# A change to a kernel

A Trainium2 kernel in Tile. Each change is traced through the code before it is run; then its result is given, and at the end why.

## The inputs

From the reference program:

~~~python
D_MODEL = 2048
BATCH = 1
SEQ = 256
DEPTH = 2
N_MIXERS = 2
N_ATTN_LAYERS = (DEPTH + N_MIXERS - 1) // N_MIXERS
N_RNN_LAYERS = DEPTH // N_MIXERS
GRID_W = 64
ROPE_THETA = 10000.0
HEAD_DIM = 128
N_Q_HEADS = D_MODEL // HEAD_DIM
N_KV_HEADS = 4
GQA_GROUP = N_Q_HEADS // N_KV_HEADS
Q_BLOCK = 128
ROPE_AXIS_DIM = HEAD_DIM // 2
ROPE_FREQS = ROPE_AXIS_DIM // 2
QKV_DIM = (N_Q_HEADS + 2 * N_KV_HEADS) * HEAD_DIM
D_RNN = D_MODEL
RNN_BLOCK_W = 256
RNN_BLOCKS = D_RNN // RNN_BLOCK_W
CONV_W = 4
CONV_LEFT = 2
CONV_RIGHT = CONV_W - 1 - CONV_LEFT
LRU_C = 8.0
D_FF = -(-8 * D_MODEL // (3 * 256)) * 256
EPS = 1e-6
kernel_name = "hybrid_axial_gqa_rglru_encoder"
_drawn_inputs = setup_inputs
def setup_inputs(seed: int = 0) -> dict:
    key = jax.random.key(seed)
    ks = jax.random.split(key, 24)
    f32 = jnp.float32
    def nrm(k, shape, fan_in):
        return jax.random.normal(k, shape, f32) * (fan_in ** -0.5)
    def small(k, shape, scale=0.01):
        return jax.random.normal(k, shape, f32) * scale
    u = jax.random.uniform(ks[15], (N_RNN_LAYERS, 2, D_RNN), f32, minval=0.9, maxval=0.999)
    s_lam = u ** (1.0 / LRU_C)
    rnn_lambda = jnp.log(s_lam) - jnp.log1p(-s_lam)
    return {
        "x": jax.random.normal(ks[0], (BATCH, SEQ, D_MODEL), f32),
        "norm_mix": 1.0 + small(ks[1], (DEPTH, D_MODEL), 0.02),
        "norm_ffn": 1.0 + small(ks[2], (DEPTH, D_MODEL), 0.02),
        "attn_w_qkv": nrm(ks[3], (N_ATTN_LAYERS, D_MODEL, QKV_DIM), D_MODEL),
        "attn_q_gain": 1.0 + small(ks[4], (N_ATTN_LAYERS, HEAD_DIM), 0.02),
        "attn_k_gain": 1.0 + small(ks[5], (N_ATTN_LAYERS, HEAD_DIM), 0.02),
        "attn_w_o": nrm(ks[6], (N_ATTN_LAYERS, N_Q_HEADS * HEAD_DIM, D_MODEL), N_Q_HEADS * HEAD_DIM),
        "rnn_w_in": nrm(ks[7], (N_RNN_LAYERS, D_MODEL, 2 * D_RNN), D_MODEL),
        "rnn_conv_w": nrm(ks[8], (N_RNN_LAYERS, CONV_W, D_RNN), CONV_W),
        "rnn_conv_b": small(ks[9], (N_RNN_LAYERS, D_RNN)),
        "rnn_w_a": nrm(ks[10], (N_RNN_LAYERS, 2, RNN_BLOCKS, RNN_BLOCK_W, RNN_BLOCK_W), RNN_BLOCK_W),
        "rnn_b_a": small(ks[11], (N_RNN_LAYERS, 2, D_RNN)),
        "rnn_w_i": nrm(ks[12], (N_RNN_LAYERS, 2, RNN_BLOCKS, RNN_BLOCK_W, RNN_BLOCK_W), RNN_BLOCK_W),
        "rnn_b_i": small(ks[13], (N_RNN_LAYERS, 2, D_RNN)),
        "rnn_lambda": rnn_lambda,
        "rnn_w_out": nrm(ks[14], (N_RNN_LAYERS, D_RNN, D_MODEL), D_RNN),
        "ffn_w_gate": nrm(ks[16], (DEPTH, D_MODEL, D_FF), D_MODEL),
        "ffn_w_up": nrm(ks[17], (DEPTH, D_MODEL, D_FF), D_MODEL),
        "ffn_w_down": nrm(ks[18], (DEPTH, D_FF, D_MODEL), D_FF),
    }
def setup_inputs(seed=0):
    import zlib
    import numpy as np
    out = dict(_drawn_inputs(seed))
    spreads = {}
    factors = {'norm_mix': 3.765,
     'norm_ffn': 2.669,
     'attn_q_gain': 8.0,
     'attn_k_gain': 8.0,
     'rnn_b_a': 44.938,
     'rnn_b_i': 32.626,
     'rnn_conv_b': 3.228}
    for name, (base, spread) in spreads.items():
        noise = np.random.default_rng([zlib.crc32(name.encode()), seed]).standard_normal(out[name].shape)
        drawn = base * np.exp(spread * noise) if base else spread * noise
        out[name] = __import__('jax').numpy.asarray(drawn.astype(out[name].dtype))
    for name, factor in factors.items():
        out[name] = (out[name] * factor).astype(out[name].dtype)
    return out
~~~

## The kernel

This version passes the check below.

~~~python
from contextlib import ExitStack
from functools import partial
import numpy as np
import concourse.bacc as bacc
import concourse.bass as bass
import concourse.tile as tile
from concourse import mybir
from concourse._compat import with_exitstack
from concourse.bass_utils import run_bass_kernel_spmd
F32 = mybir.dt.float32
F32R = mybir.dt.float32r
AF = mybir.ActivationFunctionType
ALU = mybir.AluOpType
AX = mybir.AxisListType
P = 128
S = 256
D = 2048
KT = D // P
NQ = 16
NKV = 4
GROUP = NQ // NKV
NBLK = 8
DFF = 5632
PARTS = [16, 14, 14]
HALF = 8
CHUNK = HALF * P
WIDE = 512
NW = D // WIDE
COMMON = {"nsq", "ssq", "nm", "nr", "rsq_s"}
EPS = 1e-6
LRU_C = 8.0
GRID_W = 64
WARM = 11
FIRST = 17
NORM = 9
TURN = 8
SPREAD = 22
KEYS = (24, 26, 30, 36)
VALUE = 21
USUAL = (17, 22, 17, 7)
LATE = ((10, 23, 15, 13), (5, 15, 17, 9))
GATE_BUFS = 4
WHEN = (18, 25, 32, 39, 42, 46, 50, 54, 58, 60, 62, 64, 66, 70, 74)
WHEN_LAST = (5, 9, 13, 17, 19, 20, 21, 24, 24, 25, 26, 27, 33, 39, 39)
PK = {}
_o = 0
for _n, _w in (
    ("norm_mix", 32), ("gains", 2), ("norm_ffn", 32), ("conv_w", 64), ("conv_b", 16),
    ("b_a", 32), ("b_i", 32), ("lam", 32),
):
    PK[_n] = _o
    _o += _w
PKW = _o
PK0 = 34
AXES = [64 * a + 32 * h + f for h in range(2) for a in range(2) for f in range(32)]
@with_exitstack
def trunk(ctx, tc, w, out):
    nc = tc.nc
    act, dve, pool, pe, sync = nc.scalar, nc.vector, nc.gpsimd, nc.tensor, nc.sync
    cst = ctx.enter_context(tc.tile_pool(name="cst", bufs=1))
    wp = ctx.enter_context(tc.tile_pool(name="wp", bufs=3))
    xp = ctx.enter_context(tc.tile_pool(name="xp", bufs=16))
    tp = ctx.enter_context(tc.tile_pool(name="tp", bufs=2))
    scope = [tp]
    ps_a = ctx.enter_context(tc.tile_pool(name="ps_a", bufs=4, space=bass.MemoryType.PSUM))
    ps_m = ctx.enter_context(tc.tile_pool(name="ps_m", bufs=4, space=bass.MemoryType.PSUM))
    uid = [0]
    def nm(s):
        uid[0] += 1
        return f"{s}_{uid[0]}"
    def tmp(tag, shape=(P, S), dt=F32, bufs=2):
        pl = tp if tag in COMMON else scope[-1]
        return pl.tile(list(shape), dt, tag=tag, name=nm(tag), bufs=bufs)
    newest = {}
    def follow(i, j):
        tc.add_manual_dep(
            i.ins, j.ins.name,
            mybir.DependencyInfo(mybir.DependencyClass.NoSync, mybir.DependencyReason.DATA),
            reason="order",
        )
    def load_half(src, pieces=1, then=None):
        raw = wp.tile([P, CHUNK], F32, tag="raw", name=nm("raw"), bufs=5)
        hi = wp.tile([P, CHUNK], F32R, tag="hi", name=nm("hi"), bufs=5)
        lo = wp.tile([P, CHUNK], F32R, tag="lo", name=nm("lo"), bufs=5)
        newest["load"] = sync.dma_start(out=raw.rearrange("p (a b) -> p a b", a=src.shape[1]), in_=src)
        for i in range(pieces):
            sl = slice(i * CHUNK // pieces, (i + 1) * CHUNK // pieces)
            if i == pieces - 1 and then:
                then()
            newest["cast"] = act.copy(hi[:, sl], raw[:, sl])
            dve.tensor_tensor(lo[:, sl], raw[:, sl], hi[:, sl].bitcast(F32), ALU.subtract)
        return hi, lo
    def halves(src):
        return [src[:, a : a + HALF, :] for a in range(0, KT, HALF)]
    def pairs(src):
        return [src[c] for c in range(src.shape[0])]
    def out_order(src):
        groups = [pairs(src[g]) for g in range(NW)]
        return groups[0][:-1] + groups[1][:-1] + groups[0][-1:] + groups[1][-1:] + sum(groups[2:], [])
    def ffn_order(l):
        at = np.cumsum([0] + PARTS) // 2
        units = [pairs(w[f"w_gu{l}"][i]) for i in range(at[-1])]
        seq = units[: at[1]]
        for p in range(len(PARTS)):
            more = units[at[p + 1] : at[p + 2]] if p + 1 < len(PARTS) else []
            seq += more[:1] + [pairs(w[f"w_down{l}_{p}"][g]) for g in range(NW)] + more[1:]
        return sum(seq, [])
    order = [w["w_k"][i] for i in range(2 * KT // 4)]
    order += sum((halves(w["w_qv"][h % 20]) for h in range(NQ, NQ + 20)), [])
    order += out_order(w["w_o"]) + ffn_order(0)
    for b in range(-1, NBLK):
        xin = range(2 * b + 2, 2 * b + 4) if b + 1 < NBLK else []
        yin = range(KT + 2 * b, KT + 2 * b + 2) if b >= 0 else []
        both = [halves(w["w_in"][c]) for c in (*xin, *yin)]
        order += sum(zip(*both), ()) if b < 0 else sum(both, [])
    order += out_order(w["w_out"]) + ffn_order(1)
    taken = [0]
    def half():
        n = taken[0]
        taken[0] += 1
        if n == 0:
            return load_half(order[n], 2, partial(load_x, 0, 4))
        if n < KT // 2 and n % 2 == 0:
            load_x(2 * n, 4)
        if n == KT // 2 - 2:
            load_tables()
        if n == KT // 2:
            follow(sync.dma_start(out=x_tm, in_=w["xt"]), newest["load"])
        if KT // 2 < n < KT // 2 + 3:
            token_squares(n - KT // 2 - 1)
        return load_half(order[n])
    def narrow():
        hi, lo = half()
        return [(hi[:, i * P : (i + 1) * P], lo[:, i * P : (i + 1) * P]) for i in range(HALF)]
    clock = [0]
    waiting = []
    def later(delay, fn):
        waiting.append((clock[0] + delay, fn))
    def step():
        clock[0] += 1
        due = [i for i, (t, _) in enumerate(waiting) if t <= clock[0]]
        if due:
            waiting.pop(due[0])[1]()
    def flush():
        while waiting:
            waiting.pop(0)[1]()
    def new_acc():
        return ps_a.tile([P, 2 * S], F32, tag="acc", name=nm("acc"))
    TURNED = ((0, 0), (0, 1), (1, 1), (1, 0))
    def blocks(acc, wt, xs, k0, total=KT):
        for i in range(0, len(wt), 2):
            last = k0 + i + 2 == total
            for n, (j, part) in enumerate(TURNED):
                k, w, stop = k0 + i + j, wt[i + j][part], last and n == 3
                if part:
                    pe.matmul(acc[:, S:], w, xs[k][:, :S], start=False, stop=stop)
                else:
                    pe.matmul(acc, w, xs[k], start=(k == 0), stop=stop)
                if n % 2:
                    step()
    def project(xs):
        acc = new_acc()
        for k0 in range(0, len(xs), HALF):
            blocks(acc, narrow(), xs, k0, len(xs))
        return acc
    def three(o, hi, lo, x, start, stop):
        pe.matmul(o, hi, x[:, :S], start=start, stop=False)
        pe.matmul(o, hi, x[:, S:], start=False, stop=False)
        pe.matmul(o, lo, x[:, :S], start=False, stop=stop)
    def project_sums(xs, n):
        banks = [new_acc() for _ in range(n)]
        for k0 in range(0, KT, HALF):
            for bank in banks:
                for k, (hi, lo) in enumerate(narrow(), k0):
                    three(bank[:, :S], hi, lo, xs[k], k == 0, k == KT - 1)
                    step()
        return [(bank[:, :S], bank[:, S:]) for bank in banks]
    def wide(accs, xs, k0, total):
        hi, lo = half()
        for j in range(CHUNK // WIDE):
            k = k0 + j
            wh, wl = (t[:, j * WIDE : (j + 1) * WIDE] for t in (hi, lo))
            for a in range(2):
                xh, xl = xs[k][:, a * P : (a + 1) * P], xs[k][:, S + a * P : S + (a + 1) * P]
                pe.matmul(accs[a], xh, wh, start=k == 0, stop=False)
                pe.matmul(accs[a], xl, wh, start=False, stop=False)
                step()
                pe.matmul(accs[a], xh, wl, start=False, stop=k == total - 1)
                step()
    def wide_project(xs, total):
        accs = [new_acc() for _ in range(2)]
        for k0 in range(0, total, 2):
            wide(accs, xs, k0, total)
        return accs
    def add_residual(g, accs, norm):
        for a in range(2):
            o = x_tm[:, a, g * WIDE : (g + 1) * WIDE]
            dve.tensor_tensor(o, o, accs[a], ALU.add)
        if norm is not None:
            norm.add(g)
    def output(xs, ready, norm, close):
        front = [[new_acc() for _ in range(2)] for _ in range(2)]
        for accs in front:
            for k0 in range(0, ready, 2):
                wide(accs, xs, k0, KT)
        flush()
        close()
        for g in range(NW):
            if g < 2:
                wide(front[g], xs, ready, KT)
            add_residual(g, front[g] if g < 2 else wide_project(xs, KT), norm)
        norm.finish()
    def evac(acc, tag):
        t = tmp(tag, bufs=3 if tag == "hy" else 2)
        act.copy(t, acc[:, S:])
        dve.tensor_tensor(t, acc[:, :S], t, ALU.add)
        return t
    def split(dst, src):
        dve.tensor_copy(dst[:, :S], src)
        dve.tensor_tensor(dst[:, S:], src, dst[:, :S].bitcast(F32), ALU.subtract)
    x_tm = cst.tile([P, 2, D], F32, tag="x", name="x")
    ident = cst.tile([P, P], F32, tag="ident", name="ident")
    pk = cst.tile([P, PKW], F32, tag="pk", name="pk")
    at = ctx.enter_context(ExitStack())
    ap = at.enter_context(tc.tile_pool(name="ap", bufs=2))
    scope.append(ap)
    xq = [ap.tile([P, 4, S], F32, tag=f"xq{k}", name=f"xq{k}", bufs=1) for k in range(KT // 4)]
    cn = ap.tile([P, 2 * S], F32, tag="cn", name="cn", bufs=1)
    ones = cst.tile([P, P], F32, tag="ones", name="ones")
    act.dma_start(out=pk[:, :PK0], in_=w["pk"][:, :PK0])
    pool.memset(ones, 1.0)
    idle = ps_m.tile([P, P], F32, tag="pm", name=nm("pm"))
    for i in range(WARM):
        pe.matmul(idle, ones, ones, start=True, stop=True)
    rope_c, rope_s = cn[:, :S], cn[:, S:]
    def col(name, i):
        o = PK[name] + i
        return pk[:, o : o + 1]
    class Norm:
        def __init__(self, gname, gofs):
            self.g = (gname, gofs)
            self.xs = []
            self.ss = tmp("ssq", (P, 2, NW))
        def scale(self, src):
            k = len(self.xs)
            g = col(self.g[0], self.g[1] + k)
            t = xp.tile([P, 2 * S], F32R, tag="xg", name=nm("xg"), bufs=16)
            act.activation(t[:, :S], src, AF.Copy, scale=g)
            dve.scalar_tensor_tensor(t[:, S:], src, g, t[:, :S].bitcast(F32), ALU.mult, ALU.subtract)
            self.xs.append(t)
        def square(self, g, a):
            sq = tmp("nsq", (P, WIDE))
            o = x_tm[:, a, g * WIDE : (g + 1) * WIDE]
            return act.activation(sq, o, AF.Square, accum_out=self.ss[:, a, g : g + 1])
        def add(self, g):
            later(TURN, partial(self.turn, g))
            for a in range(2):
                self.square(g, a)
        def turn(self, g):
            for i in range(2):
                pst = ps_m.tile([P, 2, S], F32, tag="pm", name=nm("pm"))
                for j in range(2):
                    c = g * WIDE + (2 * i + j) * P
                    for a in range(2):
                        pe.transpose(pst[:, j, a * P : (a + 1) * P], x_tm[:, a, c : c + P], ident)
                for j in range(2):
                    self.scale(pst[:, j, :])
        def mean(self):
            ms = tmp("nm", (P, 2))
            dve.tensor_reduce(ms, self.ss, AX.X, ALU.add)
            return ms
        def finish(self):
            ms = self.mean()
            dve.tensor_scalar(ms, ms, 1.0 / D, EPS, ALU.mult, ALU.add)
            self.r = rsqrt(ms, "nr")
        def spread(self):
            dg, pst = tmp("dg", bufs=1), ps_m.tile([P, 2 * S], F32, tag="pm", name=nm("pm"))
            for a in range(2):
                sl = slice(a * P, a * P + P)
                dve.tensor_scalar(dg[:, sl], ident, self.r[:, a : a + 1], None, ALU.mult)
                pe.matmul(pst[:, sl], ones, dg[:, sl], start=True, stop=True)
            self.row = tmp("row", bufs=1)
            act.copy(self.row, pst[:, :S])
    def rsqrt(v, tag):
        shape = v.shape
        r = tmp(tag, shape)
        t = tmp("rsq_t" if shape[1] == S else "rsq_s", shape)
        table_act(t, v, AF.Ln)
        table_act(r, t, AF.Exp, scale=-0.5)
        dve.tensor_tensor(t, v, r, ALU.mult)
        dve.scalar_tensor_tensor(t, t, -0.5, r, ALU.mult, ALU.mult)
        dve.scalar_tensor_tensor(r, t, 1.5, r, ALU.add, ALU.mult)
        return r
    prev = [None]
    def table_op(i):
        if prev[0] is not None:
            follow(i, prev[0])
        prev[0] = i
    def table_act(*a, **k):
        table_op(act.activation(*a, **k))
    def ln_exp_tables():
        table_op(act.preload_act_table_set("natural_log_exp_and_others"))
    ln_exp_tables()
    n0 = Norm("norm_mix", 0)
    def load_x(k0, n):
        a = k0 % 4
        sync.dma_start(out=xq[k0 // 4][:, a : a + n, :], in_=w["x"][:, k0 : k0 + n, :])
        for k in range(n):
            n0.scale(xq[k0 // 4][:, a + k, :])
    eb = ap.tile([P, S], F32, tag="eb", name="eb", bufs=1)
    ebt = ap.tile([P, 2], F32, tag="ebt", name="ebt", bufs=1)
    gq = ap.tile([P, 1], F32, tag="gq", name="gq", bufs=1)
    rope = []
    r_t = []
    def token_squares(a):
        for g in range(NW):
            follow(n0.square(g, a), newest["cast"])
    def load_tables():
        sync.dma_start(out=cn, in_=w["cn"][:, : 2 * S])
        sync.dma_start(out=ident, in_=w["cn"][:, 2 * S :])
        dve.tensor_scalar(gq, col("gains", 0), float(P) ** -0.5, None, ALU.mult)
        tabs = [ap.tile([P, S], F32, tag=f"rope{k}", name=f"rope{k}", bufs=1) for k in range(2)]
        for t, src in zip(tabs, (rope_c, rope_s)):
            act.activation(t, src, AF.Copy, scale=gq)
        for src in (rope_c, rope_s):
            act.activation(src, src, AF.Copy, scale=col("gains", 1))
        rope.extend([tabs, (rope_c, rope_s)])
    def first_rms():
        ms = n0.mean()
        dve.tensor_scalar(ebt, ms, EPS / D, EPS * EPS, ALU.mult, ALU.add)
        dg = eb
        for a in range(2):
            dve.tensor_scalar(dg[:, a * P : (a + 1) * P], ident, ebt[:, a : a + 1], None, ALU.mult)
        dve.tensor_scalar(ms, ms, 1.0 / D, EPS, ALU.mult, ALU.add)
        r_t.append(rsqrt(ms, "rt0"))
        keys_values()
        pst = ps_m.tile([P, 2 * S], F32, tag="pm", name=nm("pm"))
        for a in range(2):
            sl = slice(a * P, a * P + P)
            pe.matmul(pst[:, sl], ones, dg[:, sl], start=True, stop=True)
        act.copy(eb, pst[:, :S])
    k_acc = [new_acc() for _ in range(NKV)]
    for i in range(2 * KT // 4):
        wt = narrow()
        for j in range(2):
            blocks(k_acc[2 * (i % 2) + j], wt[4 * j : 4 * j + 4], n0.xs, 4 * (i // 2))
    later(FIRST, first_rms)
    def rope_sum(y, tabs, dst, eng=pool):
        c, s = tabs
        b = tmp("hb")
        for i in range(2):
            j = 1 - i
            eng.tensor_tensor(b[64 * j : 64 * j + 64], y[64 * i : 64 * i + 64], s[64 * i : 64 * i + 64], ALU.mult)
        eng.tensor_tensor(dst, y, c, ALU.mult)
        eng.tensor_tensor(dst, dst, b, ALU.add)
    def key(h, acc):
        y = evac(acc, "hy")
        sq = tmp("hsq" if h < 2 else "hq")
        act.activation(sq, y, AF.Square)
        pair = tmp("pr", (P, 2, S)) if h % 2 == 0 else None
        kf.extend([pair[:, i, :] for i in range(2)] if pair is not None else [])
        rope_sum(y, rope[1], kf[h], dve if h < 2 else pool)
        def stage():
            pst = ps_m.tile([P, 2 * S], F32, tag="pm", name=nm("pm"))
            pe.matmul(pst[:, :S], ones, sq, start=True, stop=True)
            v = tmp("fg")
            dve.scalar_tensor_tensor(v, pst[:, :S], 1.0 / P, eb, ALU.mult, ALU.add)
            dve.tensor_tensor(kf[h], kf[h], rsqrt(v, "fu"), ALU.mult)
            split(kT[h], kf[h])
        later(KEYS[h], stage)
    kf = []
    kT, vt = [], []
    def keys_values():
        kv = [ap.tile([P, 2, 2 * S], F32R, tag=f"xq{k}", name=f"kv{k}", bufs=1) for k in range(KT // 4)]
        kT.extend(kv[h // 2][:, h % 2, :] for h in range(NKV))
        vt.extend(kv[2 + h // 2][:, h % 2, :].rearrange("p (a b d) -> p a b d", a=2, b=2) for h in range(NKV))
    for h in range(NKV):
        key(h, k_acc[h])
    def value(h, acc):
        t = evac(acc, "hy")
        def stage():
            pst = ps_m.tile([P, 2 * S], F32, tag="pm", name=nm("pm"))
            for a in range(2):
                pe.transpose(pst[:, a * P : (a + 1) * P], t[:, a * P : (a + 1) * P], ident)
            for a in range(2):
                src, r = pst[:, a * P : (a + 1) * P], r_t[0][:, a : a + 1]
                act.activation(vt[h][:, 0, a, :], src, AF.Copy, scale=r)
                dve.scalar_tensor_tensor(vt[h][:, 1, a, :], src, r, vt[h][:, 0, a, :].bitcast(F32), ALU.mult, ALU.subtract)
        later(VALUE, stage)
    for h in range(NKV):
        value(h, project(n0.xs))
    sync.dma_start(out=pk[:, PK0:], in_=w["pk"][:, PK0:])
    def attend(h, acc, dst):
        late = h >= NQ - 1
        eng = dve if late else pool
        d_sum, d_sc, d_turn, d_val = LATE[h - NQ] if h >= NQ - 2 else USUAL
        g = h // GROUP
        y = evac(acc, "hy")
        q = tmp("hq")
        rope_sum(y, rope[0], q, eng)
        qs = tmp("qs", (P, 2 * S), F32R)
        split(qs, q)
        ms = tmp("ms", (P, 2))
        def sums():
            yt = ps_m.tile([P, 2, P], F32, tag="pm", name=nm("pm"))
            for a in range(2):
                pe.transpose(yt[:, a, :], y[:, a * P : (a + 1) * P], ident)
            for a in range(2):
                act.activation(yt[:, a, :], yt[:, a, :], AF.Square, accum_out=ms[:, a : a + 1])
        def scores():
            sc = ps_m.tile([P, 2, S], F32, tag="pm", name=nm("pm"))
            for a in range(2):
                three(sc[:, a, :], qs[:, a * P : (a + 1) * P], qs[:, S + a * P : S + (a + 1) * P], kT[g], True, True)
            v = tmp("hv2", (P, 2))
            dve.scalar_tensor_tensor(v, ms, 1.0 / P, ebt, ALU.mult, ALU.add)
            f = rsqrt(v, "hf2")
            mx = tmp("mx", (P, 2))
            dve.tensor_reduce(mx, sc, AX.X, ALU.max, negate=True)
            dve.tensor_tensor(mx, mx, f, ALU.mult)
            pr = tmp("pr", (P, 2, S))
            sm = tmp("sm", (P, 2))
            for a in range(2):
                o = slice(a, a + 1)
                table_act(pr[:, a, :], sc[:, a, :], AF.Exp, bias=mx[:, o], scale=f[:, o], accum_out=sm[:, o])
            rs = tmp("rs", (P, 2))
            dve.reciprocal(rs, sm)
            for a in range(2):
                eng.tensor_scalar(pr[:, a, :], pr[:, a, :], rs[:, a : a + 1], 1.0, ALU.mult, ALU.mult)
            def turn():
                pt = ps_m.tile([P, 2, S], F32, tag="pm", name=nm("pm"))
                for b in range(2):
                    for a in range(2):
                        pe.transpose(pt[:, b, a * P : (a + 1) * P], pr[:, a, b * P : (b + 1) * P], ident)
                pT = [tmp(f"pT{b}", (P, 2 * S), F32R) for b in range(2)]
                for b in range(2):
                    act.copy(pT[b][:, :S], pt[:, b, :])
                    dve.tensor_tensor(pT[b][:, S:], pt[:, b, :], pT[b][:, :S].bitcast(F32), ALU.subtract)
                def values():
                    po = ps_m.tile([P, 2 * S], F32, tag="pm", name=nm("pm"))
                    for b in range(2):
                        three(po[:, :S], vt[g][:, 0, b, :], vt[g][:, 1, b, :], pT[b], b == 0, b == 1)
                    split(dst, po[:, :S])
                later(d_val, values)
            later(d_turn, turn)
        later(d_sum, sums)
        later(d_sc, scores)
    def act_pair():
        return xp.tile([P, 2, 2 * S], F32R, tag="act", name=nm("act"), bufs=9)
    def act_tiles(n):
        return [t[:, i, :] for t in [act_pair() for _ in range(n // 2)] for i in range(2)]
    o_t = act_tiles(NQ)
    for h in range(NQ):
        attend(h, project(n0.xs), o_t[h])
    cs = cst.tile([P, 32], F32, tag="cs", name="cs")
    ncs = cst.tile([P, 32], F32, tag="ncs", name="ncs")
    def decay_constants():
        lam = pk[:, PK["lam"] : PK["lam"] + 32]
        e, s, s2, q = (tmp(f"lr{i}", (P, 32), bufs=1) for i in range(4))
        dve.tensor_scalar(s, lam, -1.0, None, ALU.mult)
        dve.tensor_tensor(e, lam, s, ALU.max)
        table_act(e, e, AF.Exp, scale=-1.0)
        dve.tensor_scalar(s2, e, 2.0, None, ALU.add)
        dve.reciprocal(s2, s2)
        dve.tensor_tensor(e, e, s2, ALU.mult)
        dve.tensor_tensor(s2, e, e, ALU.mult)
        dve.tensor_scalar(q, s2, 2.0 / 15.0, 2.0 / 13.0, ALU.mult, ALU.add)
        for d in (11, 9, 7, 5, 3, 1):
            dve.tensor_tensor(q, q, s2, ALU.mult)
            dve.tensor_scalar(q, q, 2.0 / d, None, ALU.add)
        dve.tensor_tensor(q, q, e, ALU.mult)
        dve.scalar_tensor_tensor(q, s, 0.0, q, ALU.max, ALU.add)
        dve.tensor_scalar(cs, q, LRU_C, None, ALU.mult)
        dve.tensor_scalar(ncs, q, -LRU_C, None, ALU.mult)
    def end_attention():
        decay_constants()
        at.close()
        scope.pop()
    nf = Norm("norm_ffn", 0)
    output(o_t, KT - 2, nf, end_attention)
    def ffn(norm, nxt):
        ft = ExitStack()
        scope.append(ft.enter_context(tc.tile_pool(name="fp", bufs=2)))
        def unit():
            accs = wide_project(norm.xs, KT)
            h, t = tmp("fh", (P, 2, S)), act_pair()
            for a in range(2):
                r = norm.r[:, a : a + 1]
                sg = tmp("fs")
                table_act(sg, accs[a][:, :S], AF.Silu, scale=r)
                dve.scalar_tensor_tensor(h[:, a, :], accs[a][:, S:], r, sg, ALU.mult, ALU.mult)
            def turn():
                pst = ps_m.tile([P, 2, S], F32, tag="pm", name=nm("pm"))
                for j in range(2):
                    for a in range(2):
                        pe.transpose(pst[:, j, a * P : (a + 1) * P], h[:, a, j * P : (j + 1) * P], ident)
                act.copy(t[:, :, :S], pst)
                dve.tensor_tensor(t[:, :, S:], pst, t[:, :, :S].bitcast(F32), ALU.subtract)
            later(TURN, turn)
            return [t[:, 0, :], t[:, 1, :]]
        hid = sum((unit() for _ in range(PARTS[0] // 2)), [])
        for p in range(len(PARTS)):
            last = p == len(PARTS) - 1
            cur = hid
            hid = [] if last else unit()
            for g in range(NW):
                add_residual(g, wide_project(cur, PARTS[p]), nxt if last else None)
                if last and nxt is None:
                    sl = slice(g * WIDE, (g + 1) * WIDE)
                    for a in range(2):
                        sync.dma_start(out=out[:, a, sl], in_=x_tm[:, a, sl])
            if not last:
                hid += sum((unit() for _ in range(PARTS[p + 1] // 2 - 1)), [])
        if nxt is not None:
            nxt.finish()
        scope.pop()
        ft.close()
    nr = Norm("norm_mix", KT)
    ffn(nf, nr)
    rt = ctx.enter_context(ExitStack())
    scope.append(rt.enter_context(tc.tile_pool(name="rp", bufs=2)))
    later(SPREAD, nr.spread)
    def conv_branch(ct, bank):
        acc, run = bank
        b = tmp("cb", (P, S + 4))
        pool.memset(b[:, 0:2], 0.0)
        pool.memset(b[:, S + 2 : S + 4], 0.0)
        dve.tensor_tensor(b[:, 2 : S + 2], acc, nr.row, ALU.mult)
        xc = tmp("xc", bufs=4)
        act.activation(run, b[:, 0:S], AF.Identity, bias=col("conv_b", ct), scale=col("conv_w", ct))
        for k in range(1, 4):
            o = xc if k == 3 else run
            dve.scalar_tensor_tensor(o, b[:, k : k + S], col("conv_w", KT * k + ct), run, ALU.mult, ALU.add)
        xs = tmp("xs", (P, 2 * S), F32R, bufs=4)
        split(xs, xc)
        return xc, xs
    def gelu_branch(ct):
        acc, y = project_sums(nr.xs, 1)[0]
        if ct >= KT - 2:
            y = tmp("gl")
        dve.tensor_tensor(y, acc, nr.row, ALU.mult)
        return y
    gate_w = {}
    def load_gates(n):
        if n >= 4 * NBLK:
            return
        b, g = divmod(n, 4)
        lo = tmp("glo", (P, 4, P), F32R, bufs=GATE_BUFS)
        hi = tmp("ghi", (P, 4, P), F32R, bufs=GATE_BUFS)
        raw = tmp("graw", (P, 4, P), bufs=2)
        sync.dma_start(out=raw, in_=w["w_gates"][b, :, 4 * g : 4 * g + 4, :])
        act.copy(hi, raw)
        pool.tensor_tensor(lo, raw, hi[:].bitcast(F32), ALU.subtract)
        gate_w[n] = hi, lo
    class Block:
        def __init__(self, b):
            self.b = b
            self.eng = pool if b < NBLK - 1 else dve
            self.xcs, self.ys = [], []
            self.gate, self.th, self.hs = {}, {}, {}
        def gelu(self):
            for y in self.ys:
                table_act(y, y, AF.Gelu_apprx_tanh)
        def gates(self, g):
            b = self.b
            hi, lo = gate_w.pop(4 * b + g)
            pst = ps_m.tile([P, 2 * S], F32, tag="pm", name=nm("pm"))
            for j in range(2):
                o = pst[:, j * S : (j + 1) * S]
                for k in range(2):
                    m = 2 * k + j
                    x = self.xcs[k][1]
                    three(o, hi[:, m, :], lo[:, m, :], x, k == 0, k == 1)
            load_gates(4 * b + g + GATE_BUFS)
            for j in range(2):
                bias = col("b_a" if g < 2 else "b_i", (g % 2) * KT + 2 * b + j)
                sg = tmp(f"sg{g}")
                table_act(sg, pst[:, j * S : (j + 1) * S], AF.Sigmoid, bias=bias)
                if g >= 2:
                    pool.tensor_tensor(sg, sg, self.xcs[j][0], ALU.mult)
                else:
                    self.th[g, j] = pst[:, j * S : (j + 1) * S]
                    c = g * KT + 2 * b + j
                    table_act(self.th[g, j], sg, AF.Tanh, scale=cs[:, c : c + 1])
                self.gate[g, j] = sg
        def decay(self, d, j):
            a, th, c = self.gate[d, j], self.th[d, j], d * KT + 2 * self.b + j
            table_act(a, a, AF.Exp, scale=ncs[:, c : c + 1])
            q = tmp("sq", bufs=4)
            act.activation(q, a, AF.Square)
            dve.scalar_tensor_tensor(th, q, 1.0, th, ALU.add, ALU.mult)
        def scan(self, d, j):
            a, th = self.gate[d, j], self.th[d, j]
            table_act(th, th, AF.Sqrt)
            dve.tensor_tensor(th, th, self.gate[2 + d, j], ALU.mult)
            h = tmp("h", bufs=4)
            if d == 0:
                dve.tensor_tensor_scan(h, a, th, 0.0, ALU.mult, ALU.add)
            else:
                dve.tensor_tensor_scan(h[:, ::-1], a[:, ::-1], th[:, ::-1], 0.0, ALU.mult, ALU.add)
                self.eng.tensor_tensor(self.hs[j], self.hs[j], h, ALU.add)
            self.hs.setdefault(j, h)
        def finish(self, j):
            y = self.ys[j]
            dve.tensor_tensor(y, self.hs[j], y, ALU.mult)
            split(g_t[2 * self.b + j], y)
    g_t = act_tiles(KT)
    units = [(d, j) for j in range(2) for d in range(2)]
    blk = nxt = None
    for b in range(-1, NBLK):
        blk, nxt = nxt, Block(b + 1) if b + 1 < NBLK else None
        if blk:
            work = [partial(blk.gates, g) for g in range(4)]
            work += [partial(blk.decay, *u) for u in units]
            work += [partial(blk.scan, *u) for u in units]
            work += [blk.gelu] + [partial(blk.finish, j) for j in range(2)]
            when = WHEN if nxt else WHEN_LAST
            for t, fn in zip(when, work):
                later(t, fn)
        if nxt:
            banks = [] if blk else project_sums(nr.xs, 2)
            nxt.xcs = [
                conv_branch(2 * b + 2 + i, banks[i] if banks else project_sums(nr.xs, 1)[0]) for i in range(2)
            ]
            if not blk:
                for g in range(GATE_BUFS):
                    load_gates(g)
        if blk:
            blk.ys = [gelu_branch(2 * b + i) for i in range(2)]
    def end_recurrence():
        rt.close()
        scope.pop()
    nf = Norm("norm_ffn", KT)
    output(g_t, KT - 2, nf, end_recurrence)
    ffn(nf, None)
def _tiles(a):
    k, n = a.shape
    return np.ascontiguousarray(a.reshape(k // P, P, n // P, P).transpose(2, 1, 0, 3))
def _wide(a):
    k, n = a.shape
    return np.ascontiguousarray(a.reshape(k // (2 * P), 2, P, n // WIDE, WIDE).transpose(3, 0, 2, 1, 4))
def _feat(a):
    return a.reshape(-1, P).T
def _consts():
    f = np.float32
    nf = P // 4
    freqs = f(10000.0) ** (-np.arange(nf, dtype=f) / f(nf))
    p = np.array(AXES)
    t = np.arange(S)
    axis, half, fr = p // 64, (p % 64) // 32, freqs[p % 32]
    pos = np.where(axis[:, None] == 0, (t // GRID_W)[None, :], (t % GRID_W)[None, :]).astype(f)
    ang = pos * fr[:, None]
    sgn = np.where(half == 0, f(1.0), f(-1.0))[:, None]
    eye = np.eye(P, dtype=f)
    return np.ascontiguousarray(np.concatenate([np.cos(ang), np.sin(ang) * sgn, eye], 1).astype(f))
def kernel(**inp):
    inp = {k: np.asarray(v) for k, v in inp.items()}
    pk = np.concatenate(
        [
            _feat(inp["norm_mix"]), np.stack([inp["attn_q_gain"][0], inp["attn_k_gain"][0]], 1)[AXES],
            _feat(inp["norm_ffn"]), _feat(inp["rnn_conv_w"][0]),
            _feat(inp["rnn_conv_b"][0]), _feat(inp["rnn_b_a"][0]), _feat(inp["rnn_b_i"][0]),
            _feat(inp["rnn_lambda"][0]),
        ],
        1,
    )
    w_qkv = inp["attn_w_qkv"][0]
    heads = np.arange((NQ + NKV) * P).reshape(-1, P)[:, AXES].reshape(-1)
    w_qk, w_v = w_qkv[:, heads], w_qkv[:, (NQ + NKV) * P :]
    w_k = w_qk[:, NQ * P :].reshape(4, 4, P, 2, 2, P).transpose(0, 3, 2, 4, 1, 5)
    w_k = np.ascontiguousarray(w_k).reshape(8, P, HALF, P)
    arr = {
        "x": np.ascontiguousarray(inp["x"][0].reshape(S, KT, P).transpose(2, 1, 0)),
        "xt": np.ascontiguousarray(inp["x"][0].reshape(2, P, D).transpose(1, 0, 2)),
        "pk": np.ascontiguousarray(pk),
        "cn": _consts(),
        "w_qv": _tiles(np.concatenate([w_qk[:, : NQ * P], w_v], 1)),
        "w_k": w_k,
        "w_o": _wide(inp["attn_w_o"][0]),
        "w_in": _tiles(inp["rnn_w_in"][0]),
        "w_out": _wide(inp["rnn_w_out"][0]),
    }
    gates = np.concatenate([inp["rnn_w_a"][0], inp["rnn_w_i"][0]], 0)
    gates = gates.reshape(4, NBLK, 2, P, 2, P).transpose(1, 3, 0, 2, 4, 5)
    arr["w_gates"] = np.ascontiguousarray(gates).reshape(NBLK, P, 16, P)
    for l in range(2):
        both = np.stack([inp[f"ffn_w_{m}"][l].reshape(D, -1, S) for m in ("gate", "up")], 2)
        arr[f"w_gu{l}"] = _wide(both.reshape(D, -1))
        r0 = 0
        for p, n in enumerate(PARTS):
            arr[f"w_down{l}_{p}"] = _wide(inp["ffn_w_down"][l][r0 * P : (r0 + n) * P])
            r0 += n
    nc = bacc.Bacc("TRN2", target_bir_lowering=False, num_devices=1)
    w = {n: nc.dram_tensor(f"in_{n}_dram", a.shape, F32, kind="ExternalInput").ap() for n, a in arr.items()}
    out = nc.dram_tensor("out_0_dram", (P, 2, D), F32, kind="ExternalOutput").ap()
    with tile.TileContext(nc, schedule_with_timeline_sim=True) as tc:
        with tc.manual_schedule(engines={mybir.EngineType.PE}):
            trunk(tc, w, out)
    r = run_bass_kernel_spmd(nc, [{f"in_{n}_dram": a for n, a in arr.items()}], core_ids=[0])
    got = np.asarray(r.results[0]["out_0_dram"])
    return np.ascontiguousarray(got.transpose(1, 0, 2)).reshape(1, S, D)
~~~

## The check

Each version is built for the chip and then run in the instruction-level simulator with its race detector on. The run must end, and the outputs must be finite and agree with the reference within bounds. A version can fail by a data race, a semaphore race, a deadlock, NaN or inf, wrong values, a read of memory that it has not written, or a refusal by the build. The simulator fills memory that was never written with NaN and refuses most reads of bytes that still belong to an earlier tile. Tile gives a tile its slot at its first write; tiles of one tag take their slots in the order in which the code first writes them, while other ready work may be reordered; a deadlock over slots is found when the kernel is built. The race detector takes semaphore waits and drains, with what follows from them, as order. Queue order serves between TensorE's matmuls and transposes, except in the row-tile case below; on another engine it does not order a compute instruction's write after an earlier compute instruction's read, whatever the distance. It also counts as data races, when nothing orders them, two engines on one PSUM bank and 32-partition quadrant, reads included; two matmuls from different row tiles of one tiling mode into one bank and quadrant; and two Pool instructions in which different Q7 cores both read or both write the same 16 partitions, the cores being counted from each operand's start partition. A wait on an engine's compute instruction covers its earlier compute instructions. Most reads of SBUF or PSUM bytes last written under another tensor's name are refused, padding included.

## Change 1, to the kernel above

~~~diff
--- before.py
+++ after.py
@@ -31,14 +31,16 @@
 LRU_C = 8.0
 GRID_W = 64
 WARM = 11
-FIRST = 17
+FIRST = 20
+ONES = 18
 NORM = 9
 TURN = 8
 SPREAD = 22
-KEYS = (24, 26, 30, 36)
-VALUE = 21
-USUAL = (17, 22, 17, 7)
-LATE = ((10, 23, 15, 13), (5, 15, 17, 9))
+ROTATE = (6, 10, 14, 18)
+KEYS = (42, 45, 48, 51)
+VALUE = 30
+USUAL = (17, 22, 17, 8, 9)
+LATE = ((10, 23, 15, 13, 9), (5, 15, 17, 9, 5))
 GATE_BUFS = 4
 WHEN = (18, 25, 32, 39, 42, 46, 50, 54, 58, 60, 62, 64, 66, 70, 74)
 WHEN_LAST = (5, 9, 13, 17, 19, 20, 21, 24, 24, 25, 26, 27, 33, 39, 39)
@@ -124,11 +126,12 @@
             load_x(2 * n, 4)
         if n == KT // 2 - 2:
             load_tables()
-        if n == KT // 2:
+        got = load_half(order[n])
+        if n == KT // 2 + 1:
             follow(sync.dma_start(out=x_tm, in_=w["xt"]), newest["load"])
-        if KT // 2 < n < KT // 2 + 3:
-            token_squares(n - KT // 2 - 1)
-        return load_half(order[n])
+        if KT // 2 + 2 <= n < KT // 2 + 6:
+            token_squares(n - KT // 2 - 2)
+        return got
     def narrow():
         hi, lo = half()
         return [(hi[:, i * P : (i + 1) * P], lo[:, i * P : (i + 1) * P]) for i in range(HALF)]
@@ -211,7 +214,7 @@
             add_residual(g, front[g] if g < 2 else wide_project(xs, KT), norm)
         norm.finish()
     def evac(acc, tag):
-        t = tmp(tag, bufs=3 if tag == "hy" else 2)
+        t = tmp(tag, bufs=4)
         act.copy(t, acc[:, S:])
         dve.tensor_tensor(t, acc[:, :S], t, ALU.add)
         return t
@@ -312,8 +315,8 @@
     gq = ap.tile([P, 1], F32, tag="gq", name="gq", bufs=1)
     rope = []
     r_t = []
-    def token_squares(a):
-        for g in range(NW):
+    def token_squares(g):
+        for a in range(2):
             follow(n0.square(g, a), newest["cast"])
     def load_tables():
         sync.dma_start(out=cn, in_=w["cn"][:, : 2 * S])
@@ -334,11 +337,13 @@
         dve.tensor_scalar(ms, ms, 1.0 / D, EPS, ALU.mult, ALU.add)
         r_t.append(rsqrt(ms, "rt0"))
         keys_values()
-        pst = ps_m.tile([P, 2 * S], F32, tag="pm", name=nm("pm"))
-        for a in range(2):
-            sl = slice(a * P, a * P + P)
-            pe.matmul(pst[:, sl], ones, dg[:, sl], start=True, stop=True)
-        act.copy(eb, pst[:, :S])
+        def over_tokens():
+            pst = ps_m.tile([P, 2 * S], F32, tag="pm", name=nm("pm"))
+            for a in range(2):
+                sl = slice(a * P, a * P + P)
+                pe.matmul(pst[:, sl], ones, dg[:, sl], start=True, stop=True)
+            act.copy(eb, pst[:, :S])
+        later(ONES, over_tokens)
     k_acc = [new_acc() for _ in range(NKV)]
     for i in range(2 * KT // 4):
         wt = narrow()
@@ -356,10 +361,11 @@
     def key(h, acc):
         y = evac(acc, "hy")
         sq = tmp("hsq" if h < 2 else "hq")
-        act.activation(sq, y, AF.Square)
         pair = tmp("pr", (P, 2, S)) if h % 2 == 0 else None
         kf.extend([pair[:, i, :] for i in range(2)] if pair is not None else [])
-        rope_sum(y, rope[1], kf[h], dve if h < 2 else pool)
+        def rotate():
+            act.activation(sq, y, AF.Square)
+            rope_sum(y, rope[1], kf[h], dve)
         def stage():
             pst = ps_m.tile([P, 2 * S], F32, tag="pm", name=nm("pm"))
             pe.matmul(pst[:, :S], ones, sq, start=True, stop=True)
@@ -367,6 +373,7 @@
             dve.scalar_tensor_tensor(v, pst[:, :S], 1.0 / P, eb, ALU.mult, ALU.add)
             dve.tensor_tensor(kf[h], kf[h], rsqrt(v, "fu"), ALU.mult)
             split(kT[h], kf[h])
+        later(ROTATE[h], rotate)
         later(KEYS[h], stage)
     kf = []
     kT, vt = [], []
@@ -393,13 +400,12 @@
     def attend(h, acc, dst):
         late = h >= NQ - 1
         eng = dve if late else pool
-        d_sum, d_sc, d_turn, d_val = LATE[h - NQ] if h >= NQ - 2 else USUAL
+        d_sum, d_sc, d_turn, d_val, d_split = LATE[h - NQ] if h >= NQ - 2 else USUAL
         g = h // GROUP
         y = evac(acc, "hy")
         q = tmp("hq")
         rope_sum(y, rope[0], q, eng)
         qs = tmp("qs", (P, 2 * S), F32R)
-        split(qs, q)
         ms = tmp("ms", (P, 2))
         def sums():
             yt = ps_m.tile([P, 2, P], F32, tag="pm", name=nm("pm"))
@@ -431,17 +437,17 @@
                 for b in range(2):
                     for a in range(2):
                         pe.transpose(pt[:, b, a * P : (a + 1) * P], pr[:, a, b * P : (b + 1) * P], ident)
-                pT = [tmp(f"pT{b}", (P, 2 * S), F32R) for b in range(2)]
-                for b in range(2):
-                    act.copy(pT[b][:, :S], pt[:, b, :])
-                    dve.tensor_tensor(pT[b][:, S:], pt[:, b, :], pT[b][:, :S].bitcast(F32), ALU.subtract)
+                pT = tmp("pT", (P, 2, 2 * S), F32R)
+                act.copy(pT[:, :, :S], pt)
+                dve.tensor_tensor(pT[:, :, S:], pt, pT[:, :, :S].bitcast(F32), ALU.subtract)
                 def values():
                     po = ps_m.tile([P, 2 * S], F32, tag="pm", name=nm("pm"))
                     for b in range(2):
-                        three(po[:, :S], vt[g][:, 0, b, :], vt[g][:, 1, b, :], pT[b], b == 0, b == 1)
+                        three(po[:, :S], vt[g][:, 0, b, :], vt[g][:, 1, b, :], pT[:, b, :], b == 0, b == 1)
                     split(dst, po[:, :S])
                 later(d_val, values)
             later(d_turn, turn)
+        later(d_split, partial(split, qs, q))
         later(d_sum, sums)
         later(d_sc, scores)
     def act_pair():
@@ -488,14 +494,15 @@
                 sg = tmp("fs")
                 table_act(sg, accs[a][:, :S], AF.Silu, scale=r)
                 dve.scalar_tensor_tensor(h[:, a, :], accs[a][:, S:], r, sg, ALU.mult, ALU.mult)
-            def turn():
-                pst = ps_m.tile([P, 2, S], F32, tag="pm", name=nm("pm"))
-                for j in range(2):
-                    for a in range(2):
-                        pe.transpose(pst[:, j, a * P : (a + 1) * P], h[:, a, j * P : (j + 1) * P], ident)
-                act.copy(t[:, :, :S], pst)
-                dve.tensor_tensor(t[:, :, S:], pst, t[:, :, :S].bitcast(F32), ALU.subtract)
-            later(TURN, turn)
+            turned, ht = tmp("ft", (P, 2, S)), tmp("ht", (P, 2, S))
+            dve.transpose(turned, h)
+            for i in range(4):
+                of = turned[32 * i : 32 * i + 32].rearrange("p a (k j c) -> p k a j c", k=2, j=4)
+                for j in range(4):
+                    to = ht[32 * j : 32 * j + 32].rearrange("p k (a i c) -> p k a i c", a=2, i=4)
+                    act.copy(to[:, :, :, i, :], of[:, :, :, j, :])
+            act.copy(t[:, :, :S], ht)
+            dve.tensor_tensor(t[:, :, S:], ht, t[:, :, :S].bitcast(F32), ALU.subtract)
             return [t[:, 0, :], t[:, 1, :]]
         hid = sum((unit() for _ in range(PARTS[0] // 2)), [])
         for p in range(len(PARTS)):
~~~

### Trace

1. The diff, hunk by hunk.
- Constants: `FIRST` 17→20, new `ONES`, new `ROTATE`, larger `KEYS` and `VALUE`, and a fifth field in `USUAL` and `LATE`.
- `half()`: `load_half` now runs first, the `x_tm` load moves from n=8 to n=9, and `token_squares` moves from n=9,10 to n=10..13.
- `evac`: tag `hy` has 4 buffers.
- `token_squares(g)`: one 512-column group, both token halves, per call.
- `first_rms`: the ones-matmul into `eb` becomes `over_tokens`, delayed by `ONES`.
- `key`: square and rope move into `rotate`, all rope on VectorE.
- `attend`: `split(qs, q)` is delayed, and `pT0`/`pT1` become one `pT` tile.
- FFN `unit`: the TensorE transposes become `dve.transpose` plus 16 ScalarE copies through `ft` and `ht`.

2. The clock. `blocks` steps at n=1 and n=3 of each weight pair. A `narrow()` of 8 weights therefore gives 4 pairs × 2 = 8 steps. The K loop takes n=0..7; call its end c0. `later(FIRST, first_rms)` is registered at c0, as the first entry of `waiting`. Value head 0 then takes n=8 at c0 and n=9 at c0+8. Head 1 takes n=10 at c0+16 and n=11 at c0+24. Head 2 takes n=12 at c0+32 and n=13 at c0+40. Neither `key` nor `value` steps the clock itself.

3. `x_tm` load. At n=9 `follow(sync.dma_start(out=x_tm, ...), newest["load"])` runs, where `newest["load"]` is the load for n=9. The first square is at n=10, so the data has its writer first. The edge to the previous load runs backwards in the code and makes no cycle.

4. Are all columns of `n0.ss` written before they are read? The writes come from `if KT // 2 + 2 <= n < KT // 2 + 6: token_squares(n - KT // 2 - 2)`. Each call writes `self.ss[:, a, g : g + 1]` for a=0,1.
- n=10 (c0+16) writes g=0.
- n=11 (c0+24) writes g=1.
- n=12 (c0+32) writes g=2.
- n=13 (c0+40) writes g=3.

The read is `dve.tensor_reduce(ms, self.ss, AX.X, ALU.add)` over the whole (P, 2, 4) tile, in `mean()`, called by `first_rms`. `step` pops the first due entry. At c0+20 `first_rms` is due and heads the list, so nothing can delay it. That point lies within the blocks of n=10, before n=11 is taken.

So at the reduce only column 0 of each half is written; columns 1, 2 and 3 have no writer in front of it. In the old code the squares were at n=9 and 10, the last at c0+16, and `FIRST` was 17, one step later. The new writes end at c0+40, and 20 does not cover that.

5. Could something else fill those columns, or could the scheduler place the squares first? `self.ss = tmp("ssq", (P, 2, NW))` has no memset. `n0` is the first `Norm`, so its slot has no earlier `ssq` tile behind it. Dependencies follow the traced order: the reduce reads `ss`, then the squares of g=1..3 write it, so those squares wait for the read. Reordering cannot turn this into a read after write. The reduce takes 6 of 8 values per partition from bytes nobody wrote. These are NaN fill, and they flow into `ms`, `ebt`, `r_t[0]` and `eb`.

6. Remaining places: `over_tokens` is due at c0+38. It reads `dg` (which is `eb`), then copies over it. The key stages are due at c0+42, 45, 48 and 51, after it. `rotate` runs at 6, 10, 14 and 18, before the stages, and `rope` was filled at n=6. `keys_values` at c0+20 precedes every use of `kT` and `vt`; the first value stage is at c0+46.

7. `hy` slots. The four keys take four slots. Value 0's evac at c0+16 needs key 0's slot, last read at c0+6. Value 1 at c0+32 needs key 1 (c0+10). Attend 0 at c0+80 needs value 0's slot, read at c0+46. No cycle over slots arises.

8. Delayed split. `d_split` is 9 against `d_sc` 22 or 23, and 5 against 15 for the last head. `qs` is written before `three` reads it. `flush` pops in list order, where the split stands in front of sums and scores. The merged `pT` holds 4 KiB × 2, the same bytes as before, and its PSUM source spans one 2 KiB bank.

9. Space in attention, in bytes: `cst` 18656, `wp` 61440, `xp` 69632, `tp` about 4352, `ap` about 55296. That totals about 209376 against about 208 KiB usable, the figure on the Trainium skill's SBUF page. It fits with some 3.5 KB spare. In the FFN `ap` is closed, and the 8 KiB for `ft` and `ht` fits easily.

10. FFN transpose. The Trainium skill's VectorE page says the engine transposes 32×32 blocks only, so blocks must be moved afterwards. Block result: `turned[32i+r, a, (k j c)]` = `h[32i+c, a, (k j r)]`. The copies send it to `ht[32j+r, k, a*128+32i+c]`. Feature k*128+32j+r then sits on partition 32j+r at token a*128+32i+c, which is what `norm`-side consumers expect. Start partitions are 0, 32, 64 and 96, and later dims step within the row. The 16 copies cover all of `ht`. Whether the transpose accepts 4-byte elements the printed pages do not settle.

11. Weighing. Step 4 is certain on every schedule and falls early, during the second value head. The FFN transpose's legality is the only possible earlier refusal at build, and nothing shown speaks against it. The forecast is that the run meets the reduce over `n0.ss` with columns 1..3 never written, a read of unwritten memory; NaN in later tiles would be its consequence.

Verdict before the run: it reads memory that it has not written, or goes out of bounds (chance of passing: 3 in 100).

### Result

The version read memory that it had not written, or went out of bounds.

~~~text
RuntimeError: Attempt to read data for sbuf tensor ssq_2_102 (id: 15) accessed memory that's partially uninitialized
~~~

## Trying a fix

Step 4 found this: `ssq_2_102` is `n0.ss`, "partially uninitialized" because the reduce at c0+20 precedes groups 1 to 3, the last squared at c0+40. `FIRST` must exceed 40; `KEYS` must shift equally, since `over_tokens` then comes at c0+59. The per-group squares stay.

~~~diff
--- before.py
+++ after.py
@@ -32,5 +32,5 @@
 GRID_W = 64
 WARM = 11
-FIRST = 20
+FIRST = 41
 ONES = 18
 NORM = 9
@@ -38,5 +38,5 @@
 SPREAD = 22
 ROTATE = (6, 10, 14, 18)
-KEYS = (42, 45, 48, 51)
+KEYS = (63, 66, 69, 72)
 VALUE = 30
 USUAL = (17, 22, 17, 8, 9)
~~~

The reduce at c0+41 follows all four groups. `over_tokens` at c0+59 precedes the key stages at 63 to 72. Value 0's stage at c0+46 still finds `r_t` and `vt`. The last `hq` key tile is read at c0+72, before attend 0 at c0+80, and no tile grows. The hidden risk is the FFN's `dve.transpose` of 4-byte elements: it built, but its values were never reached. Passing is more likely than not. Chance of passing: 80 in 100.

The patched version passed the check.

The pass confirms the order: the reduce at c0+41 now follows the last squares at c0+40, and the change's spread of squares stays. It cures the fault; the patched version was not run on a chip. "`KEYS` must shift equally" is false: the first key stage has only to come after c0+59, so a shift of 18 would do. Value 0's stage now stands 5 steps after `first_rms`, not 26.

## Why change 1 failed

The deciding rule comes from the code and the result: a read sees only writes traced before it, and `ss` has no memset. In the kernel before the change, the squares came at c0+8 and c0+16, one token half each, and `FIRST = 17` fired one step after the last. On a chip, six leftover values per partition would enter `ms`, then `ebt`, `eb` and `r_t`.

The trace in hindsight. Step 4 decided it. Steps 2, 6, 7, 8 and 9 recount correctly, including about 209376 bytes.

Step 10 has a false clause, "which is what `norm`-side consumers expect". The tiles from `unit` become `cur` and are read by `wide_project(cur, PARTS[p])`, the down projection. The index mapping itself is right.

Step 10 left open whether the transpose accepts 4-byte elements. The patched version leaves those lines alone and passes, so build and simulator accept them; on a chip this is not run. Step 5's NaN spreading was not seen, because the read was refused first. The patched run showed no second fault.

To carry over. When a change spreads the writes of a tile over more scheduled calls, or moves them or a delayed reader, put the last write and the reader on one clock and check that every byte that is read is written in front of the read.
